# A change to a kernel

A Trainium2 kernel in raw Bass. Each change is traced through the code before it is run; then its result is given, and at the end why.

## The inputs

From the reference program:

~~~python
D_MODEL = 1024
BATCH = 1
SEQ = 256
DEPTH = 2
GRID_W = 64
CTX_LEN = 256
NA_HEADS = 8
NA_HEAD_DIM = 64
NA_WIDTH = NA_HEADS * NA_HEAD_DIM
NA_KR_MAX = 8
NA_KC = 16
SC_WIDTH = D_MODEL - NA_WIDTH
SC_CONV_W = 3
IN_WIDTH = 3 * NA_WIDTH + 3 * SC_WIDTH
CONF_CONV_W = 31
N_EXPERTS = 16
N_GROUPS = 4
EXPERTS_PER_GROUP = N_EXPERTS // N_GROUPS
TOP_K = 2
EXPERT_FF = 512
N_EVEN = (DEPTH + 1) // 2
N_ODD = DEPTH // 2
EPS = 1e-6
kernel_name = "hybrid_natten_shortconv_conformer_grouped_moe_dit"
SPLITS = [NA_WIDTH, 2 * NA_WIDTH, 3 * NA_WIDTH, 3 * NA_WIDTH + SC_WIDTH, 3 * NA_WIDTH + 2 * SC_WIDTH]
_drawn_inputs = setup_inputs
def setup_inputs(seed: int = 0) -> dict:
    key = jax.random.key(seed)
    ks = iter(jax.random.split(key, 32))
    nrm = lambda shape, s: jax.random.normal(next(ks), shape, jnp.float32) * s
    d = D_MODEL
    return {
        "x": nrm((BATCH, SEQ, d), 1.0),
        "c": nrm((BATCH, d), 1.0),
        "ctx": nrm((BATCH, CTX_LEN, d), 1.0),
        "c_ctx": nrm((d,), 1.0),
        "norm1_g": 1.0 + nrm((DEPTH, d), 0.02),
        "norm2_g": 1.0 + nrm((DEPTH, d), 0.02),
        "w_mod": nrm((DEPTH, d, 6 * d), 0.5 * d ** -0.5),
        "b_mod": nrm((DEPTH, 6 * d), 0.02),
        "na_w_in": nrm((N_EVEN, d, IN_WIDTH), d ** -0.5),
        "na_rpb": nrm((N_EVEN, NA_HEADS, 2 * NA_KR_MAX - 1, 2 * NA_KC - 1), 0.02),
        "sc_conv_w": nrm((N_EVEN, SC_CONV_W, SC_WIDTH), SC_CONV_W ** -0.5),
        "ab_w_out": nrm((N_EVEN, d, d), d ** -0.5),
        "cf_pw1_w": nrm((N_ODD, d, 2 * d), d ** -0.5),
        "cf_pw1_b": nrm((N_ODD, 2 * d), 0.02),
        "cf_dw_w": nrm((N_ODD, CONF_CONV_W, d), CONF_CONV_W ** -0.5),
        "cf_dw_b": nrm((N_ODD, d), 0.02),
        "cf_ln_g": 1.0 + nrm((N_ODD, d), 0.02),
        "cf_ln_b": nrm((N_ODD, d), 0.02),
        "cf_pw2_w": nrm((N_ODD, d, d), d ** -0.5),
        "cf_pw2_b": nrm((N_ODD, d), 0.02),
        "router_w": nrm((d, N_EXPERTS), d ** -0.5),
        "router_b": nrm((N_EXPERTS,), 0.01),
        "moe_w1": nrm((DEPTH, N_EXPERTS, d, EXPERT_FF), d ** -0.5),
        "moe_w3": nrm((DEPTH, N_EXPERTS, d, EXPERT_FF), d ** -0.5),
        "moe_w2": nrm((DEPTH, N_EXPERTS, EXPERT_FF, d), EXPERT_FF ** -0.5),
        "final_g": 1.0 + nrm((d,), 0.02),
    }
def setup_inputs(seed=0):
    import zlib
    import numpy as np
    out = dict(_drawn_inputs(seed))
    spreads = {}
    factors = {'na_rpb': 64.0,
     'cf_pw1_b': 5.407,
     'cf_ln_g': 16.992,
     'cf_ln_b': 7.218,
     'cf_pw2_b': 13.894,
     'final_g': 8.093}
    for name, (base, spread) in spreads.items():
        noise = np.random.default_rng([zlib.crc32(name.encode()), seed]).standard_normal(out[name].shape)
        drawn = base * np.exp(spread * noise) if base else spread * noise
        out[name] = __import__('jax').numpy.asarray(drawn.astype(out[name].dtype))
    for name, factor in factors.items():
        out[name] = (out[name] * factor).astype(out[name].dtype)
    return out
~~~

## The kernel

This version passes the check below. Parts that the changes do not touch are left out, as marked.

~~~python
from contextlib import ExitStack
from dataclasses import dataclass
import concourse.bass as bass
from concourse import mybir
F32 = mybir.dt.float32
F32R = mybir.dt.float32r
I32 = mybir.dt.int32
ALU = mybir.AluOpType
ACT = mybir.ActivationFunctionType
AX = mybir.AxisListType
P = 128
D = 1024
KC = D // P
SEQ = 256
CTX = 256
NT = SEQ // P
HALF = 512
# ... lines 18 to 26 left out
EXPERTS = 16
GROUPS = 4
PER_GROUP = EXPERTS // GROUPS
# ... lines 30 to 41 left out
QUAD = 32
QW = D // 4
C_ID, C_TRI, C_ROW = 0, P, 2 * P
# ... lines 45 to 47 left out
C_OFF = C_LOW + PER_GROUP ** 2
C_STACK = C_OFF + PER_GROUP ** 2
C_KEY = C_STACK + QUAD
C_FULL = C_KEY + EXPERTS
C_N = C_FULL + EXPERTS
R_C, R_CC, R_G, R_B, R_CONV, R_PW1, R_DWB, R_LNG, R_LNB = 0, 8, 16, 24, 40, 52, 68, 76, 84
R_N = 92
R_EARLY = R_CONV
# ... lines 56 to 61 left out
BW, BY, BX, BT, BG = (0, 1), (2, 3), (4, 5), 6, 7
# ... lines 63 to 100 left out
FIRST = first_stream()
SECOND = second_stream()
# ... lines 103 to 113 left out
SLOTS = 64
# ... lines 115 to 154 left out
        self.at = {u: n for n, u in enumerate(self.order)}
# ... lines 156 to 171 left out
MAIN = Plan([[("S", 0, (0,), (1,))],
# ... lines 173 to 177 left out
OVER = Plan([[("D", S_, (0,))],
# ... lines 179 to 184 left out
TURNS = max(MAIN.n_turns, OVER.n_turns)
BATCH_MAX = max(MAIN.batch_n + OVER.batch_n)
N_UNITS = MAIN.n_units
def ring_plan():
    slot, before, filled = {}, {}, {}
    held, fills = [None] * RING, [0] * RING
    def put(key, s, follows=None):
# ... lines 192 to 217 left out
class Pass:
    def __init__(self, L, i, sems, base):
        self.L, self.i, self.sems, self.base = L, i, sems, base
        self.plan = (MAIN, OVER)[i]
    def wait(self, eng, name, k):
        eng.wait_ge(self.sems[name], self.base * MAIN.total[name] + k)
    def sem(self, name):
        return self.sems[name]
# ... lines 226 to 239 left out
def program(nc, x, c, ctx, c_ctx, norm1_g, norm2_g, w_mod, b_mod, na_w_in, na_rpb, sc_conv_w, ab_w_out,
            cf_pw1_w, cf_pw1_b, cf_dw_w, cf_dw_b, cf_ln_g, cf_ln_b, cf_pw2_w, cf_pw2_b, router_w, router_b,
            moe_w1, moe_w3, moe_w2, final_g, consts, bias_scratch, mod_scratch, out):
    with ExitStack() as stack:
        def sb(name, shape, dt=F32):
            return stack.enter_context(nc.sbuf_tensor(name, shape, dt))
        def sem(name):
            return stack.enter_context(nc.semaphore(name))
        ring_at = nc.sbuf_base + 31 & ~31
        ring = sb("ring", [P, RING, UNIT])
        xres = sb("xres", [P, NT, D])
        mods_at = nc.sbuf_base
        mods = sb("mods", [P, 6 * D])
# ... lines 253 to 255 left out
        mrow = sb("mrow", [P, 2, QW])
        bmr_at = nc.sbuf_base
        bmr = sb("bmr", [P, 6, QW])
        gnr = sb("gnr", [P, 3, QW])
        cst = sb("cst", [P, C_N])
# ... lines 261 to 267 stand in the diff
        pair = sb("pair", [P, KC, QUAD])
        room = nc.sbuf_usable_end - nc.sbuf_base - 64
        arena = nc.sbuf_base + 31 & ~31
        sb("arena", [P, room // 4])
        def at(name, shape, kb, dt=F32, base=None):
            n = 4
            for s in shape[1:]:
                n *= s
            where = (arena if base is None else base) + int(kb * 1024)
            assert base is not None or int(kb * 1024) + n <= room, (name, kb, room)
            return nc.alloc_sbuf_tensor_at(name, shape, dt, offset=where)
# ... lines 279 to 283 left out
        hx = at("hx", [P, NT, D], 32)
# ... lines 285 to 297 stand in the diff
        klo = at("klo", [P, 4, SEQ + CTX], 24, F32R)
# ... lines 299 to 308 left out
        gated = at("gated", [P, 4, SEQ], 64.5)
        smx = sb("smx", [P, 3, 2])
        ytmp = at("ytmp", [P, 2, BLOCK], 30.5)
        htok = at("htok", [P, NT, D], 0)
        pick = at("pick", [P, NT, TURNS, 2, SLOTS], 0, F32R)
        xg = at("xg", [P, 2, KC, BATCH_MAX], 18)
        hthi = at("hthi", [P, NT, D], 30, F32R)
        htlo = at("htlo", [P, NT, D], 38, F32R)
        big = at("big", [P, NT, EXPERTS, EXPERTS], 46)
        order_of = at("order_of", [P, EXPERTS, EXPERTS], 48)
        gs = at("gs", [P, NT, EXPERTS], 49)
        wps = at("wps", [P, NT, EXPERTS], 49.125)
# ... lines 321 to 323 left out
        rt = at("rt", [P, 14, NT, EXPERTS], 55.5)
        pairs = at("pairs", [P, 2, NT * GROUPS, PER_GROUP ** 2], 58)
# ... lines 326 to 331 stand in the diff
        fThi = at("fThi", [P, KC, SEQ], 0, F32R)
# ... lines 333 to 339 left out
        dg = at("dg", [P, 2, SHIFTS, STEPS, QUAD], 34)
        urep = at("urep", [P, 3, SHIFTS, REP], 42)
        sThi = at("sThi", [P, KC, SEQ], 34, F32R)
# ... lines 343 to 349 stand in the diff
        ident = cst[:, C_ID:C_ID + P]
# ... lines 351 to 355 left out
        small_in = sem("small_in")
# ... lines 357 to 363 left out
        rows_clear = sem("rows_clear")
        mod_row = sem("mod_row")
# ... lines 366 to 381 left out
        squares = sem("squares")
        meansq = sem("meansq")
        root = sem("root")
        h_set = sem("h_set")
        h_T = sem("h_T")
        hT_rounded = sem("hT_rounded")
# ... lines 388 to 410 left out
        x_mixed = sem("x_mixed")
        vec = sem("vec")
        chosen = sem("chosen")
# ... lines 414 to 419 stand in the diff
        gate_set = sem("gate_set")
# ... lines 421 to 437 left out
        def main_pass(L):
            return Pass(L, 0, main_sems, L)
# ... lines 440 to 460 left out
        def _(eng):
# ... lines 462 to 529 left out
            def replicate(ch):
# ... lines 531 to 533 left out
                for s in range(SHIFTS // 2):
                    for g in range(SHIFTS):
                        eng.dma_start(urep[s * QUAD:(s + 1) * QUAD, ch % 3, g, :],
                                      uT[g * QUAD:(g + 1) * QUAD, ch, s:s + REP]).then_inc(rep_in[ch % 3], 16)
# ... lines 538 to 549 left out
        def _(eng):
            nc.gpsimd.memset(ones[:], 1.0).then_inc(ones_set, 1)
            nc.gpsimd.memset(rpbt[:], 0.0).then_inc(rpb_set, 1)
# ... lines 553 to 559 stand in the diff
               .then_inc(mod_bias_in, 16)
            for i, src in enumerate((norm2_g[0:1], norm1_g[1:2], norm2_g[1:2])):
                eng.dma_start(quads(gnr[:, i:i + 1, :]), src.rearrange("v (q n) -> q v n", q=4)).then_inc(mod_bias_in, 16)
            def mod_move(v):
                eng.wait_ge(mod_row, v - 1)
                eng.dma_start(mod_scratch[v].rearrange("(q n) -> q n", q=4),
                              mrow[0:P:QUAD, v % 2, :]).then_inc(mod_out[v % 2], 16)
# ... lines 567 to 569 left out
            def gate_fill(v):
                eng.wait_ge(mod_out[v % 2], 16 * (v // 2))
                for half in range(2):
                    eng.dma_start(g2h[half * SLOTS:(half + 1) * SLOTS, :],
                                  mod_scratch[v, half * HALF:(half + 1) * HALF].partition_broadcast(SLOTS)).then_inc(g2_in, 16)
# ... lines 575 to 579 left out
            eng.dma_start(bias_scratch, rpbt[:].unsqueeze(1).broadcast_to([HEADS * 7, GRID_W, P])).then_inc(rpb_out, 16)
            def load_bias(h):
                for t in range(NT):
                    for half in range(2):
                        src = bass.AP(tensor=bias_scratch.tensor, offset=(h * 7 + 3 - 2 * t - half) * GRID_W * P + GRID_W - 1,
                                      ap=[[P - 1, GRID_W], [GRID_W * P, ROWS], [1, GRID_W]])
# ... lines 586 to 592 stand in the diff
                load_bias(h)
            for v in range(2, 5):
# ... lines 595 to 604 left out
            eng.wait_ge(h_set, 2)
# ... lines 606 to 639 left out
        def _(eng):
# ... lines 641 to 648 left out
            def norm(n, srcs, dsts, ready=lambda i: None):
                for i, (s, d) in enumerate(zip(srcs, dsts)):
                    ready(i)
                    A.activation(d, s, ACT.Square, accum_out=stat[:, 0, i:i + 1]).then_inc(squares, 1)
                eng.wait_ge(meansq, n)
                A.activation(stat[:, 2, 0:len(srcs)], stat[:, 1, 0:len(srcs)], ACT.Sqrt).then_inc(root, 1)
# ... lines 655 to 742 left out
            def exp_of(n):
# ... lines 744 to 746 left out
                A.activation(prob[:, n % 2, :], ps[:, 4 + n % 2, :], ACT.Exp, bias=smx[:, 0, n % 2:n % 2 + 1],
                             accum_out=smx[:, 1, n % 2:n % 2 + 1]).then_inc(exped, 1)
# ... lines 749 to 753 left out
            for n in range(1, 16 + 2):
                if 2 <= n < 16:
                    exp_of(n)
                if 1 <= n <= 16:
# ... lines 758 to 763 left out
                    A.copy(probT[:, m % 4], ps[:, m % 2, :].rearrange("p (k n) -> p k n", k=4)).then_inc(probT_set, 1)
                if n >= 2 and (n - 2) % 4 == 3:
                    hp = (n - 2) // 4
                    eng.wait_ge(attended, 2 * (hp + 1))
                    A.copy(catHi[:, hp, :], ps[:, 2 + hp % 2, 0:SEQ]).then_inc(a_rounded, 1)
# ... lines 769 to 786 stand in the diff
                    def gathered(b, k0, ks, bank):
                        taken[0] += 1
                        n = plan.batch_n[b]
                        p.wait(eng, "g_made", taken[0])
                        A.copy(xg[:, b % 2, k0:k0 + ks, 0:n], ps[:, bank, 0:ks * n].rearrange("p (k n) -> p k n", k=ks)) \
                         .then_inc(p.sem("g_taken"), 1)
                    def spread_copy(m, a):
                        taken[0] += 1
                        p.wait(eng, "g_made", taken[0])
                        A.copy(spread[:, m % 2, a, :], ps[:, BG, 0:SEQ]).then_inc(p.sem("g_taken"), 1)
                    def silu_of(m):
                        it = plan.items[m]
                        p.wait(eng, "used", plan.at[m, "w3", 3, len(it.places) - 1] + 1)
# ... lines 800 to 891 left out
        def _(eng):
            V = nc.vector
            own = [0]
            def link(ins):
                own[0] += 1
                ins.then_inc(vec, 1)
                eng.wait_ge(vec, own[0])
# ... lines 899 to 935 left out
            def mod_sum(v):
                bank = mod_bank(v)
                if v in SUMMED:
                    eng.wait_ge(mod_summed, v - SUMMED[0] + 1)
                else:
                    eng.wait_ge(tensor_unit, KC * (v + 1 - len(SUMMED)))
                eng.wait_ge(mod_bias_in, 16 * (4 if v < 6 else 5))
                if v >= 4:
                    eng.wait_ge(mod_out[v % 2], 16 * (v // 2 - 1))
                row = mrow[:, v % 2, :]
                sums = V.tensor_tensor(row, ps[:, bank, 0:QW], bmr[:, (v - 2) % 4 if v < 6 else v - 6, :], ALU.add)
                if v in GAINS:
                    link(sums)
                    sums = V.scalar_tensor_tensor(out=row, in0=row, scalar=1.0, in1=gnr[:, GAINS.index(v), :], op0=ALU.add, op1=ALU.mult)
                sums.then_inc(mod_row, 1)
            def mean_eps(n, count):
                eng.wait_ge(squares, n)
                V.tensor_scalar(stat[:, 1, 0:count], stat[:, 0, 0:count], 1.0 / D, EPS, ALU.mult, ALU.add).then_inc(meansq, 1)
            def inv_root(n, count):
                eng.wait_ge(root, n)
# ... lines 956 to 961 stand in the diff
            def scaled(src, dst, t, i):
                V.tensor_scalar(dst[:, t, :], src[:, t, :], stat[:, 0, i:i + 1], None, ALU.mult).then_inc(x_normed, 1)
# ... lines 964 to 966 left out
            eng.wait_ge(squares, 4)
            V.tensor_scalar(stat[:, 1, 2:4], stat[:, 0, 2:4], 1.0 / D, EPS, ALU.mult, ALU.add).then_inc(meansq, 1)
            scaled(xres, hx, 1, 1)
            eng.wait_ge(root, 2)
# ... lines 971 to 1046 left out
            for n in range(5):
                if n < 4:
                    tile_done(eng, 24 + n)
                    V.tensor_tensor(gated[:, n, :], ps[:, n % 4, 0:SEQ], cvT[:, n, :], ALU.mult).then_inc(b_set, 1)
                if n:
                    eng.wait_ge(b_rounded, n)
                    V.tensor_tensor(catLo[:, 3 + n, :], gated[:, n - 1, :], catHi[:, 3 + n, :], ALU.subtract).then_inc(proj_vec, 1)
            for n in range(2, 16):
                bias_of(n)
                if n % 2 == 0 and n <= 12:
                    upto(24 + n // 2)
# ... lines 1058 to 1063 stand in the diff
                    V.tensor_tensor(catLo[:, hp, :], ps[:, 2 + hp % 2, 0:SEQ], catHi[:, hp, :], ALU.subtract).then_inc(a_rest, 1)
            eng.wait_ge(a_rounded, 4)
            V.tensor_tensor(catLo[:, 3, :], ps[:, 3, 0:SEQ], catHi[:, 3, :], ALU.subtract).then_inc(a_rest, 1)
            def mix(n, base, gate, tmp, extra=None):
# ... lines 1068 to 1075 left out
                V.tensor_tensor(xres[:, t, cols_], xres[:, t, cols_], tmp[:, n % 2, :], ALU.add).then_inc(x_mixed, 1)
            g1 = mods[:, 2 * D:3 * D]
            mod_filled(eng, 2)
            gain2 = mods[:, 4 * D:5 * D]
            for n in range(8):
# ... lines 1081 to 1083 left out
                if n == 0:
                    mod_sum(5)
                if n == 5:
                    mod_sum(6)
# ... lines 1088 to 1106 stand in the diff
                def grp(i):
                    return rt[:, i].rearrange("p t (g e) -> p t g e", e=PER_GROUP)
# ... lines 1109 to 1115 stand in the diff
                full = [P, NT * GROUPS, PER_GROUP, PER_GROUP]
                s_i = sel.unsqueeze(3).broadcast_to(full)
                s_j = sel.unsqueeze(2).broadcast_to(full)
# ... lines 1119 to 1133 left out
                link(V.tensor_tensor(q1, q1, low, ALU.mult))
                link(V.tensor_tensor(by_pair(q0), s_j, s_i, ALU.is_gt))
                link(V.tensor_tensor(q0, q0, q1, ALU.max))
                link(V.tensor_reduce(rt[:, T1].rearrange("p t (g e) -> p (t g) e", e=PER_GROUP), by_pair(q0), AX.X, ALU.add))
# ... lines 1138 to 1158 stand in the diff
                    cap = CAP[it.kind]
                    turns = it.turns * n
                    first = C_ROW + 1 + it.first
                    slot_no = cst[:, first:first + cap]
# ... lines 1163 to 1171 left out
                    shape = list(dst.shape)
                    V.tensor_tensor(dst, slot_no.unsqueeze(1).broadcast_to(shape), at_.unsqueeze(3).broadcast_to(shape), ALU.is_equal) \
                     .then_inc(p.sem("picked"), 1)
                def mark_from(p, i, half):
# ... lines 1176 to 1181 stand in the diff
                link(V.tensor_tensor(big[:, 0], order_of[:], number.unsqueeze(1).broadcast_to(square), ALU.mult))
                link(V.tensor_reduce(rt[:, W4, 0, :], big[:, 0], AX.X, ALU.add))
                V.tensor_copy(flag[:, L, 0:EXPERTS], rt[:, W4, 0, :]).then_inc(flag_set, 1)
                def sorted_of(dst, src):
                    link(V.tensor_tensor(big[:], order_of[:].unsqueeze(1).broadcast_to(both), src.unsqueeze(2).broadcast_to(both), ALU.mult))
# ... lines 1187 to 1194 stand in the diff
                link(V.tensor_reduce(rt[:, T2, 0, 0:1], rt[:, W4, 1, :], AX.X, ALU.max))
                V.tensor_copy(flag[:, L, EXPERTS:EXPERTS + 1], rt[:, T2, 0, 0:1]).then_inc(flag_set, 1)
                eng.wait_ge(g2_in, 32 * (L + 1))
                def run(p):
                    plan = p.plan
                    def hid_mul(m):
                        it = plan.items[m]
                        for a in range(it.turns):
                            p.wait(eng, "silu_set", it.turn + a + 1)
                            V.tensor_tensor(hid[:, a, :], silu[:, a, :], ps[:, BW[a], 2 * P:4 * P], ALU.mult).then_inc(p.sem("hid_set"), 1)
                    def y_scale(m):
                        it = plan.items[m]
                        p.wait(eng, "used", plan.at[m, "w2", 3, len(it.places) - 1] + 1)
                        for a in range(it.turns):
                            V.tensor_tensor(yg[:, a, :], ps[:, BY[a], :], g2h, ALU.mult).then_inc(p.sem("y_set"), 1)
# ... lines 1210 to 1214 left out
                    def add(m, i):
# ... lines 1216 to 1260 left out
            for t in range(NT):
                modulated(fh, t, mods[:, 0:D])
            for t in range(NT):
# ... lines 1264 to 1270 stand in the diff
            rest_second(6)
# ... lines 1272 to 1276 left out
            def stack(ch):
# ... lines 1278 to 1280 left out
                one = cst[:, C_STACK:C_STACK + QUAD].unsqueeze(1).unsqueeze(1).broadcast_to(full)
# ... lines 1282 to 1303 left out
            eng.wait_ge(root, 5)
            link(V.reciprocal(vB[:], rB[:]))
            for q in range(4):
                V.tensor_tensor(cT[:, 2 * q:2 * q + 2, :], cT[:, 2 * q:2 * q + 2, :],
                                vB[:].unsqueeze(1).broadcast_to(wide), ALU.mult).then_inc(centred, 1)
            for q in range(4):
                eng.wait_ge(s_rounded, q + 1)
                V.tensor_tensor(sTlo[:, 2 * q:2 * q + 2, :], sT[:, 2 * q:2 * q + 2, :], sThi[:, 2 * q:2 * q + 2, :],
                                ALU.subtract).then_inc(s_rest, 1)
# ... lines 1313 to 1315 left out
            for n in range(8):
# ... lines 1317 to 1328 stand in the diff
            eng.wait_ge(final_in, 16)
            for t in range(NT):
                V.scalar_tensor_tensor(out=fh[:, t, :], in0=xres[:, t, :], scalar=stat[:, 0, t:t + 1], in1=mods[:, 0:D],
                                       op0=ALU.mult, op1=ALU.mult).then_inc(out_set, 1)
        @block.tensor
        def _(eng):
# ... lines 1335 to 1348 left out
            def mods_before(u, most=None):
                while mod_units and mod_units[0][0] < u and most != 0:
# ... lines 1351 to 1356 stand in the diff
            eng.wait_ge(consts_in, 16)
            eng.wait_ge(early_in, 16 * 4)
            T.transpose(ps[:, 4, 0:R_EARLY], early[:], cst[0:R_EARLY, C_ID:C_ID + R_EARLY]).then_inc(rows_T, 1)
# ... lines 1360 to 1367 left out
            T.transpose(ps[:, 5, 0:R_N - R_EARLY], stage[:], cst[0:R_N - R_EARLY, C_ID:C_ID + R_N - R_EARLY]).then_inc(rows_T, 1)
# ... lines 1369 to 1489 left out
            def score(n):
# ... lines 1491 to 1493 left out
                head = slice(lo, lo + DH)
# ... lines 1495 to 1500 stand in the diff
                if n % 4 == 0 and hp >= 2:
# ... lines 1502 to 1526 left out
            for n in range(16 + 1):
                if n + 2 < 16:
                    score(n + 2)
                if n < 16:
# ... lines 1531 to 1539 left out
                    for q in range(4):
                        ins = T.transpose(ps[:, n % 2, q * P:(q + 1) * P], prob[:, n % 2, q * P:(q + 1) * P], ident)
# ... lines 1542 to 1547 stand in the diff
                if n and n % 2 == 0:
                    if n in (2, 6):
# ... lines 1550 to 1558 left out
            def after_mix(base, x0):
                def free(n):
                    if n - base >= 4:
                        eng.wait_ge(x_mixed, x0 + n - base - 3)
                return free
            for i in range(3):
                block_right(lambda k, part, t: (catHi, catLo)[part][:, k, t * P:(t + 1) * P], range(NT), four,
# ... lines 1566 to 1599 stand in the diff
                    bank_at = {}
                    def bank_free(bank):
                        if bank in bank_at:
                            p.wait(eng, "g_taken", bank_at[bank])
                        made[0] += 1
                        bank_at[bank] = made[0]
                    def gather(b, k0, ks, bank):
                        n, first, turns = plan.batch_n[b], plan.batches[b][0].turn, plan.batch_n[b] // SLOTS
                        bank_free(bank)
                        for k in range(k0, k0 + ks):
# ... lines 1610 to 1615 stand in the diff
                        return made[0]
                    def turn_spread(m, a):
                        p.wait(eng, "picked", len(plan.marks) + plan.picked[plan.items[m].batch])
                        bank_free(BG)
                        for t in range(NT):
                            sel = pick[:, t, plan.items[m].turn + a].rearrange("p h c -> p (h c)").bitcast(F32)
                            ins = T.transpose(ps[:, BG, t * P:(t + 1) * P], sel, ident)
                        ins.then_inc(p.sem("g_made"), 1)
                    spread_at = {}
                    def spread_one(m, i):
                        it = plan.items[m]
                        x, t = it.subs[i]
                        if i == 0:
                            p.wait(eng, "y_rest", it.turn + it.turns)
                            p.wait(eng, "g_taken", spread_at[m])
# ... lines 1631 to 1685 left out
                    def third(m):
# ... lines 1687 to 1691 left out
                        for q in range(4):
# ... lines 1693 to 1699 left out
                            for a in range(it.turns):
                                for half in range(2):
                                    for x, u in enumerate(units):
                                        lo = half * SLOTS + x * width
                                        o = q % 2 * P + q // 2 * SLOTS + x * width
                                        ins = T.matmul(ps[lo:lo + width, BY[a], :], hidT[:, a, o:o + width],
                                                       raw[:, p.slot(u), half * HALF:(half + 1) * HALF], start=(q == 0), stop=(q == 3))
# ... lines 1707 to 1712 stand in the diff
                        if m:
# ... lines 1714 to 1719 stand in the diff
                        else:
                            eng.wait_ge(mod_row, (6, 10)[L])
# ... lines 1722 to 1724 left out
                    third(m - 1)
# ... lines 1726 to 1732 stand in the diff
                with eng.If(over > 0):
                    main_pass(L).wait(eng, "added", MAIN.n_added)
# ... lines 1735 to 1744 left out
            for t in range(NT):
                eng.wait_ge(h_set, 2 + t + 1)
# ... lines 1747 to 1802 left out
            npj = 0
            for b in range(4):
                eng.wait_ge(unit_done, done_count(SECOND_AT[done_n - SECOND_W + 1]))
                for t in range(NT):
                    if npj >= 4:
                        eng.wait_ge(x_mixed, 8 + npj - 3)
                    dst = ps[:, npj % 4, 0:BLOCK]
                    for k in range(KC):
# ... lines 1811 to 1820 left out
                        if npj == 1 and k == 3:
# ... lines 1822 to 1829 stand in the diff
MASK_AT = {8: (0, 1, 2), 9: (3, 4), 10: (5,), 12: (6,), 14: (7,)}
def mod_bank(v):
    return 6 + v % 2 if v < 7 else BX[v % 2]
# ... lines 1833 to 1850 left out
def shape_constants():
# ... lines 1852 to 1869 left out
    k[:, C_STACK:C_STACK + QUAD] = np.tile(np.eye(QUAD), (P // QUAD, 1))
# ... lines 1871 to 1891 left out
~~~

## The check

Each version is built for the chip and then run in the instruction-level simulator with its race detector on. The run must end, and the outputs must be finite and agree with the reference within bounds. A version can fail by a data race, a semaphore race, a deadlock, NaN or inf, wrong values, a read of memory that it has not written, or a refusal by the build. The simulator fills memory that was never written with NaN and refuses most reads of bytes that still belong to an earlier tile. The race detector takes semaphore waits and drains, with what follows from them, as order. Queue order serves between TensorE's matmuls and transposes, except in the row-tile case below; on another engine it does not order a compute instruction's write after an earlier compute instruction's read, whatever the distance. It also counts as data races, when nothing orders them, two engines on one PSUM bank and 32-partition quadrant, reads included; two matmuls from different row tiles of one tiling mode into one bank and quadrant; and two Pool instructions in which different Q7 cores both read or both write the same 16 partitions, the cores being counted from each operand's start partition. A wait on an engine's compute instruction covers its earlier compute instructions. Most reads of SBUF or PSUM bytes last written under another tensor's name are refused, padding included.

## Change 1, to the kernel above

~~~diff
--- before.py
+++ after.py
@@ -261,7 +261,9 @@
         ones = sb("ones", [P, P])
         cols = sb("cols", [P, R_N])
         wq = sb("wq", [P, D // QUAD, STEPS])
-        rw = sb("rw", [P, KC, EXPERTS])
+        rw = sb("rw", [P, KC, QUAD])
+        shcol = sb("shcol", [P, 2, 4])
+        shlog = sb("shlog", [P, EXPERTS])
         rb = sb("rb", [P, EXPERTS])
         stat = sb("stat", [P, 3, 4])
         flag = sb("flag", [P, 2, EXPERTS + 1], I32)
@@ -285,13 +287,14 @@
         hc = at("hc", [P, NT, D], 40)
         ctxt = at("ctxt", [P, NT, D], 52)
         early = at("early", [R_EARLY, P], 0)
-        stage = at("stage", [R_N - R_EARLY, P], 68.625)
+        stage = at("stage", [R_N - R_EARLY, P], 48.5)
         early_rows = at("early_rows", [P, 2, QW], 20)
         smod = at("smod", [P, 2 * KC, 2], 68.5)
         xT = (at("xT", [P, KC, SEQ], 60), at("ctxT", [P, KC, SEQ], 0, base=mods_at))
         dwsort = at("dwsort", [STEPS, SHIFTS * D], 8, base=mods_at)
         rpbt = at("rpbt", [HEADS * 7, P], 48)
-        mod_acc = (at("mod_acc0", [P, D], 64.25), at("mod_acc1", [P, D], 69.15625))
+        mod_acc = (at("mod_acc0", [P, D], 64.25), at("mod_acc1", [P, D], 68.65625))
+        shrow = (at("shrow0", [P, P], 0), at("shrow1", [P, P], 24.25))
         kT = at("kT", [P, 4, SEQ + CTX], 32)
         vv = at("vv", [P, 4, NA], 40)
         khi = at("khi", [P, 4, SEQ + CTX], 8, F32R)
@@ -326,6 +329,7 @@
         hidT = at("hidT", [P, 2, 2 * P], 57.5)
         junk = at("junk", [P, NT, D], 16)
         hTr = at("hTr", [P, KC, SEQ], 60)
+        part = at("part", [P, NT, P], 68)
         yg = at("yg", [P, 2, HALF], 60)
         yhi = at("yhi", [P, 2, HALF], 64, F32R)
         ylo = at("ylo", [P, 2, HALF], 68, F32R)
@@ -343,7 +347,7 @@
         sTlo = at("sTlo", [P, KC, SEQ], 42, F32R)
         sT = at("sT", [P, KC, SEQ], 16)
         fh = at("fh", [P, NT, D], 45)
-        cs = at("cs", [P, KC, 2, SEQ], 57)
+        cs = at("cs", [P, KC, 2, SEQ], 56)
         cT = cs[:, :, 0, :]
         ytmp2 = at("ytmp2", [P, 2, BLOCK], 8)
         ps = stack.enter_context(nc.psum_tensor("ps", [P, 8, HALF], F32))
@@ -414,6 +418,12 @@
         ht_rounded = sem("ht_rounded")
         ht_rest = sem("ht_rest")
         g2_in = sem("g2_in")
+        gained_set = sem("gained_set")
+        hTr_set = sem("hTr_set")
+        hTr_vec = sem("hTr_vec")
+        logits_set = sem("logits_set")
+        shift_pe = sem("shift_pe")
+        shift_vec = sem("shift_vec")
         route_pe = sem("route_pe")
         route_act = sem("route_act")
         flag_set = sem("flag_set")
@@ -553,7 +563,8 @@
             nc.gpsimd.memset(pair[:], 0.0).then_inc(rows_clear, 1)
             nc.gpsimd.memset(bmr[:], 0.0).then_inc(rows_clear, 1)
             nc.gpsimd.memset(gnr[:], 0.0).then_inc(rows_clear, 1)
-            eng.wait_ge(rows_clear, 3)
+            nc.gpsimd.memset(rw[:], 0.0).then_inc(rows_clear, 1)
+            eng.wait_ge(rows_clear, 4)
             def quads(tile):
                 return tile[0:P:QUAD]
             eng.dma_start(quads(bmr[:, 0:4, :]), b_mod[0, 2 * D:6 * D].rearrange("(v q n) -> q v n", v=4, q=4)) \
@@ -586,7 +597,7 @@
                         dst = bias[half * GRID_W:(half + 1) * GRID_W, h, t, :].rearrange("p (r c) -> p r c", r=ROWS)
                         eng.dma_start(dst, src).then_inc(bias_in[h], 16)
             eng.dma_start(cst[:, P:], consts[:, P:]).then_inc(small_in, 16)
-            eng.dma_start(rw[:], router_w.rearrange("(k p) n -> p k n", p=P)).then_inc(small_in, 16)
+            eng.dma_start(rw[:, :, 0:EXPERTS], router_w.rearrange("(k p) n -> p k n", p=P)).then_inc(small_in, 16)
             eng.dma_start(rb[:], router_b.partition_broadcast(P)).then_inc(small_in, 16)
             eng.wait_ge(rpb_out, 16)
             for h in range(HEADS):
@@ -769,18 +780,26 @@
             round_upto(len(dense_units))
             def experts(L):
                 table(ACT.Sqrt)
-                norm(3 + 2 * L, [xres[:, 0], xres[:, 1]], [junk[:, 0], junk[:, 1]], lambda t: eng.wait_ge(x_mixed, 8 * L + 7 + t))
+                for t in range(NT):
+                    eng.wait_ge(x_mixed, 8 * L + 7 + t)
+                    A.activation(junk[:, t], xres[:, t], ACT.Square, accum_out=stat[:, 0, t:t + 1]).then_inc(squares, 1)
+                def turned(t, a):
+                    eng.wait_ge(h_T, 8 + 8 * L + 2 * t + a + 1)
+                    A.copy(hTr[:, 4 * a:4 * a + 4, t * P:(t + 1) * P],
+                           ps[:, 2 * t + a, :].rearrange("p (k n) -> p k n", k=4)).then_inc(hTr_set, 1)
+                turned(0, 0)
+                eng.wait_ge(meansq, 3 + 2 * L)
+                A.activation(stat[:, 2, 0:NT], stat[:, 1, 0:NT], ACT.Sqrt).then_inc(root, 1)
+                turned(0, 1)
                 table(ACT.Sigmoid)
                 for t in range(NT):
-                    for a in range(2):
-                        n = 8 + 8 * L + 2 * t + a
-                        eng.wait_ge(h_T, n + 1)
-                        A.copy(hTr[:, 4 * a:4 * a + 4, t * P:(t + 1) * P],
-                               ps[:, 2 * t + a, :].rearrange("p (k n) -> p k n", k=4)).then_inc(hT_rounded, 1)
+                    eng.wait_ge(route_pe, 5 * L + t + 1)
+                    A.copy(part[:, t, :], ps[:, PART_BANKS[t], 0:P]).then_inc(route_act, 1)
+                eng.wait_ge(logits_set, 2 * L + 2)
+                A.activation(rt[:, 0], rt[:, 8], ACT.Sigmoid).then_inc(route_act, 1)
                 for t in range(NT):
+                    eng.wait_ge(h_set, 4 * L + t + 1)
                     A.copy(hthi[:, t, :], htok[:, t, :]).then_inc(ht_rounded, 1)
-                eng.wait_ge(route_pe, 2 * L + 1)
-                A.activation(rt[:, 0].rearrange("p t n -> p (t n)"), ps[:, BG, 0:NT * EXPERTS], ACT.Sigmoid).then_inc(route_act, 1)
                 def run(p):
                     plan = p.plan
                     taken = [0]
@@ -956,6 +975,16 @@
                 link(V.reciprocal(stat[:, 0, 0:count], stat[:, 2, 0:count]))
             def gained(dst, t, gain):
                 link(V.tensor_tensor(dst[:, t, :], xres[:, t, :], gain, ALU.mult))
+            def gained_tokens(t):
+                V.tensor_tensor(htok[:, t, :], xres[:, t, :], gain2, ALU.mult).then_inc(gained_set, 1)
+            def shift_step(L, i):
+                eng.wait_ge(shift_pe, 3 * L + i + 1)
+                if i == 0:
+                    V.tensor_copy(shcol[:], ps[:, SHIFT_BANK, 0:2 * P].rearrange("p (h q r) -> p h q r", h=2, q=4)[:, :, :, 0]).then_inc(shift_vec, 1)
+                elif i == 1:
+                    V.tensor_copy(shrow[L][:], ps[:, SHIFT_BANK, 2 * P:2 * P + 1].broadcast_to([P, P])).then_inc(shift_vec, 1)
+                else:
+                    V.tensor_copy(shlog[:], ps[:, SHIFT_BANK, 3 * P:3 * P + EXPERTS]).then_inc(shift_vec, 1)
             def modulated(dst, t, shift):
                 V.scalar_tensor_tensor(out=dst[:, t, :], in0=dst[:, t, :], scalar=stat[:, 0, t:t + 1], in1=shift,
                                        op0=ALU.mult, op1=ALU.add).then_inc(h_set, 1)
@@ -1058,6 +1087,8 @@
                 normalised(n)
                 if n == 2:
                     mod_sum(4)
+                if n in (4, 6, 8):
+                    shift_step(0, n // 2 - 2)
                 if n % 4 == 2 and n > 2:
                     hp = n // 4 - 1
                     eng.wait_ge(a_rounded, hp + 1)
@@ -1088,19 +1119,23 @@
                 if n == 6:
                     mod_filled(eng, 4)
                     eng.wait_ge(x_mixed, 7)
-                    gained(htok, 0, gain2)
+                    gained_tokens(0)
             def experts(L):
                 eng.wait_ge(x_mixed, 8 * (L + 1))
-                gained(htok, 1, gain2)
+                gained_tokens(1)
                 mean_eps([6, 10][L], 2)
                 inv_root([3, 6][L], 2)
+                for a in range(2):
+                    eng.wait_ge(h_T, 8 + 8 * L + 2 + a + 1)
+                    V.tensor_copy(hTr[:, 4 * a:4 * a + 4, P:2 * P], ps[:, 2 + a, :].rearrange("p (k n) -> p k n", k=4)).then_inc(hTr_vec, 1)
                 mod_filled(eng, 6 * L + 3)
+                eng.wait_ge(gained_set, 2 * L + 2)
+                modulated(htok, 0, mods[:, 3 * D:4 * D])
+                eng.wait_ge(route_pe, 5 * L + 3)
+                eng.wait_ge(shift_vec, 3 * L + 3)
                 for t in range(NT):
-                    modulated(htok, t, mods[:, 3 * D:4 * D])
-                mod_sum((7, 11)[L])
-                for t in range(NT):
-                    eng.wait_ge(ht_rounded, 2 * L + t + 1)
-                    V.tensor_tensor(htlo[:, t, :], htok[:, t, :], hthi[:, t, :], ALU.subtract).then_inc(ht_rest, 1)
+                    V.scalar_tensor_tensor(out=rt[:, 8, t, :], in0=ps[:, 0, t * EXPERTS:(t + 1) * EXPERTS], scalar=stat[:, 0, t:t + 1],
+                                           in1=shlog[:], op0=ALU.mult, op1=ALU.add).then_inc(logits_set, 1)
                 (SCO, SEL, PAIR, GRP, EQ, W4, ONE, RANK, T1, GSEL, GATE, POS, RR, T2) = range(14)
                 def r(i, n=EXPERTS):
                     return rt[:, i, :, 0:n]
@@ -1109,7 +1144,7 @@
                 def by_pair(tile):
                     return tile.rearrange("p n (i j) -> p n i j", i=PER_GROUP)
                 sco = r(SCO)
-                eng.wait_ge(route_act, L + 1)
+                eng.wait_ge(route_act, 3 * L + 3)
                 eng.wait_ge(small_in, 48)
                 link(V.tensor_tensor(r(SEL), sco, rb[:].unsqueeze(1).broadcast_to([P, NT, EXPERTS]), ALU.add))
                 sel = rt[:, SEL].rearrange("p t (g e) -> p (t g) e", e=PER_GROUP)
@@ -1138,21 +1173,16 @@
                 link(V.tensor_scalar(r(GSEL), r(T1), 1.5, None, ALU.is_lt))
                 one_b = rt[:, ONE, :, 0:GROUPS].unsqueeze(3).broadcast_to([P, NT, GROUPS, PER_GROUP])
                 V.tensor_tensor(grp(GSEL), grp(GSEL), one_b, ALU.mult).then_inc(chosen, 1)
+                modulated(htok, 1, mods[:, 3 * D:4 * D])
                 eng.wait_ge(chosen, L + 1)
-                link(V.tensor_tensor(r(T1), r(GSEL), sco, ALU.mult))
-                link(V.tensor_reduce(r(T2, 1), r(T1), AX.X, ALU.add))
-                link(V.reciprocal(r(EQ, 1), r(T2, 1)))
-                link(V.tensor_tensor(r(GATE), r(T1), r(EQ, 1).broadcast_to([P, NT, EXPERTS]), ALU.mult))
-                eng.wait_ge(route_pe, 2 * L + 2)
-                cnt = ps[:, BT, 0:3 * EXPERTS]
+                eng.wait_ge(route_pe, 5 * L + 4)
+                cnt = ps[:, BT, 0:2 * EXPERTS]
                 key, rank = rt[:, RR, 0, :], rt[:, RR, 1, :]
                 square = [P, EXPERTS, EXPERTS]
                 both = [P, NT, EXPERTS, EXPERTS]
                 number = cst[:, C_ROW:C_ROW + EXPERTS]
-                link(V.scalar_tensor_tensor(out=r(POS), in0=cnt[:, 0:2 * EXPERTS].rearrange("p (t n) -> p t n", t=NT), scalar=1.0,
+                link(V.scalar_tensor_tensor(out=r(POS), in0=cnt.rearrange("p (t n) -> p t n", t=NT), scalar=1.0,
                                             in1=r(GSEL), op0=ALU.add, op1=ALU.mult))
-                link(V.scalar_tensor_tensor(out=key, in0=cnt[:, 2 * EXPERTS:3 * EXPERTS], scalar=float(EXPERTS),
-                                            in1=cst[:, C_KEY:C_KEY + EXPERTS], op0=ALU.mult, op1=ALU.add))
                 def mark(p, i, of, half):
                     m, n = p.plan.marks[i]
                     it = p.plan.items[m]
@@ -1176,6 +1206,9 @@
                     for i in range(i, len(p.plan.marks)):
                         mark(p, i, wps, half)
                 mark(main_pass(L), 0, r(POS), 0)
+                eng.wait_ge(route_pe, 5 * L + 5)
+                link(V.scalar_tensor_tensor(out=key, in0=ps[:, 2, 0:EXPERTS], scalar=float(EXPERTS),
+                                            in1=cst[:, C_KEY:C_KEY + EXPERTS], op0=ALU.mult, op1=ALU.add))
                 link(V.tensor_tensor(big[:, 0], key.unsqueeze(1).broadcast_to(square), key.unsqueeze(2).broadcast_to(square), ALU.is_gt))
                 link(V.tensor_reduce(rank, big[:, 0], AX.X, ALU.add))
                 link(V.tensor_tensor(order_of[:], rank.unsqueeze(1).broadcast_to(square), number.unsqueeze(2).broadcast_to(square), ALU.is_equal))
@@ -1187,8 +1220,16 @@
                     link(V.tensor_reduce(dst, big[:], AX.X, ALU.add))
                 sorted_of(wps[:], r(POS))
                 mark_from(main_pass(L), 1, 0)
+                for t in range(NT):
+                    eng.wait_ge(ht_rounded, 2 * L + t + 1)
+                    V.tensor_tensor(htlo[:, t, :], htok[:, t, :], hthi[:, t, :], ALU.subtract).then_inc(ht_rest, 1)
+                link(V.tensor_tensor(r(T1), r(GSEL), sco, ALU.mult))
+                link(V.tensor_reduce(r(T2, 1), r(T1), AX.X, ALU.add))
+                link(V.reciprocal(r(EQ, 1), r(T2, 1)))
+                link(V.tensor_tensor(r(GATE), r(T1), r(EQ, 1).broadcast_to([P, NT, EXPERTS]), ALU.mult))
                 sorted_of(gs[:], r(GATE))
                 mark_from(main_pass(L), 0, 1)
+                mod_sum((7, 11)[L])
                 link(V.tensor_tensor(big[:, 0], order_of[:], key.unsqueeze(1).broadcast_to(square), ALU.mult))
                 link(V.tensor_reduce(rt[:, W4, 0, :], big[:, 0], AX.X, ALU.add))
                 link(V.tensor_tensor(rt[:, W4, 1, :], rt[:, W4, 0, :], cst[:, C_FULL:C_FULL + EXPERTS], ALU.is_gt))
@@ -1264,7 +1305,7 @@
                 rest_second(t + 1)
                 for a in range(2):
                     n = 12 + 2 * t + a
-                    eng.wait_ge(hT_rounded, n - 8 + 1)
+                    eng.wait_ge(hT_rounded, n - 12 + 1)
                     hi = fThi[:, 4 * a:4 * a + 4, t * P:(t + 1) * P]
                     lo = fTlo[:, 4 * a:4 * a + 4, t * P:(t + 1) * P]
                     V.tensor_tensor(lo, ps[:, 2 * t + a, :].rearrange("p (k n) -> p k n", k=4), hi, ALU.subtract).then_inc(hT_rest, 1)
@@ -1317,12 +1358,14 @@
                 if n == 2:
                     rest_second(W_SECOND)
                 mix(n, PROJ["pw2"], mods[:, 2 * D:3 * D], ytmp2, pbB)
+                if n in (0, 2, 4):
+                    shift_step(1, n // 2)
                 if n == 1:
                     mod_sum(10)
                 if n == 6:
                     mod_filled(eng, 10)
                     eng.wait_ge(x_mixed, 15)
-                    gained(htok, 0, gain2)
+                    gained_tokens(0)
             experts(1)
             mean_eps(12, 2)
             inv_root(7, 2)
@@ -1351,6 +1394,8 @@
                     v, k = mod_units[0][1:]
                     if k == 0 and v >= 4:
                         eng.wait_ge(mod_row, v - 3)
+                    if k == 0 and mod_bank(v) == SHIFT_BANK:
+                        eng.wait_ge(shift_vec, 3)
                     mod_unit(mod_bank(v))
                     if most is not None:
                         most -= 1
@@ -1495,6 +1540,23 @@
                 rows = slice(t * P, (t + 1) * P)
                 three(ps[:, 4 + n % 2, :], qhi[head, hp, rows], qlo[head, hp, rows], khi[head, hp, :], klo[head, hp, :],
                       True, True).then_inc(scores, 1)
+            def shift_step(L, i):
+                if i == 0:
+                    eng.wait_ge(mod_row, (3, 8)[L])
+                    for h in range(2):
+                        ins = T.transpose(ps[:, SHIFT_BANK, h * P:(h + 1) * P], mrow[:, 1, h * P:(h + 1) * P], ident)
+                elif i == 1:
+                    eng.wait_ge(small_in, 48)
+                    eng.wait_ge(shift_vec, 3 * L + 1)
+                    for k in range(KC):
+                        q = k % 4
+                        ins = T.matmul(ps[q * QUAD:(q + 1) * QUAD, SHIFT_BANK, 2 * P:2 * P + 1], rw[:, k, :],
+                                       shcol[:, k % 2, k // 2:k // 2 + 1], start=(k < 4), stop=(k >= 4))
+                else:
+                    eng.wait_ge(shift_vec, 3 * L + 2)
+                    ins = T.matmul(ps[:, SHIFT_BANK, 3 * P:3 * P + EXPERTS], shrow[L][:], cst[:, C_STACK:C_STACK + EXPERTS],
+                                   start=True, stop=True)
+                ins.then_inc(shift_pe, 1)
             def attend(n):
                 hp, t = n // 4, n // 2 % 2
                 eng.wait_ge(probT_set, n + 2)
@@ -1542,6 +1604,8 @@
                     ins.then_inc(prob_T, 1)
                 if n < 16:
                     mods_before(FIRST.index(("mod", 7, 0)), 1)
+                if n in (3, 5, 7):
+                    shift_step(0, (n - 3) // 2)
                 if n == 16:
                     eng.wait_ge(a_rest, 3)
                     out_part(0, (0, 1, 2), False, False)
@@ -1566,34 +1630,47 @@
                             after_mix(PROJ["out"], 0))
             def idle_products(n):
                 for _ in range(n):
-                    T.matmul(ps[:, 2, :], ident, cst[:, C_ROW:C_ROW + HALF], start=True, stop=True)
-            def counts(bank, c, tri, one):
-                n = one.shape[-1]
-                T.matmul(ps[:, bank, c:c + 2 * n].rearrange("p (t n) -> p t n", t=2), tri, one, start=True, stop=False)
-                T.matmul(ps[:, bank, c + n:c + 2 * n], ones[:], one[:, 0, :], start=False, stop=True)
-                T.matmul(ps[:, bank, c + 2 * n:c + 3 * n], ones[:], one[:, 0, :], start=True, stop=False)
-                return T.matmul(ps[:, bank, c + 2 * n:c + 3 * n], ones[:], one[:, 1, :], start=False, stop=True)
+                    T.matmul(ps[:, 3, :], ident, cst[:, C_ROW:C_ROW + HALF], start=True, stop=True)
             def experts(L):
-                mods_before(len(FIRST) if L == 0 else len(FIRST) + len(SECOND))
-                for t in range(NT):
-                    eng.wait_ge(h_set, 4 * L + t + 1)
+                limit = len(FIRST) if L == 0 else len(FIRST) + len(SECOND)
+                def turned(t):
+                    eng.wait_ge(gained_set, 2 * L + t + 1)
                     for a in range(2):
                         for k in range(4):
                             ins = T.transpose(ps[:, 2 * t + a, k * P:(k + 1) * P],
                                               htok[:, t, (4 * a + k) * P:(4 * a + k + 1) * P], ident)
                         ins.then_inc(h_T, 1)
+                def logit_parts(t):
+                    for k in range(KC):
+                        q = k % 4
+                        ins = T.matmul(ps[q * QUAD:(q + 1) * QUAD, PART_BANKS[t], 0:P], rw[:, k, :], hTr[:, k, t * P:(t + 1) * P],
+                                       start=(k < 4), stop=(k >= 4))
+                    ins.then_inc(route_pe, 1)
+                turned(0)
+                mods_before(limit, 3)
+                turned(1)
                 eng.wait_ge(small_in, 48)
                 eng.wait_ge(mod_row, 5)
+                eng.wait_ge(hTr_set, 2 * L + 2)
+                logit_parts(0)
+                mods_before(limit, 2)
+                eng.wait_ge(hTr_vec, 2 * L + 2)
+                logit_parts(1)
+                eng.wait_ge(route_act, 3 * L + 2)
                 for t in range(NT):
-                    eng.wait_ge(hT_rounded, 8 * L + 2 * t + 2)
-                    for k in range(KC):
-                        ins = T.matmul(ps[:, BG, t * EXPERTS:(t + 1) * EXPERTS], hTr[:, k, t * P:(t + 1) * P], rw[:, k, :],
-                                       start=(k == 0), stop=(k == KC - 1))
+                    ins = T.matmul(ps[:, 0, t * EXPERTS:(t + 1) * EXPERTS], part[:, t, :], cst[:, C_STACK:C_STACK + EXPERTS],
+                                   start=True, stop=True)
                 ins.then_inc(route_pe, 1)
+                mods_before(limit)
                 idle_products(2)
                 eng.wait_ge(chosen, L + 1)
-                counts(BT, 0, cst[:, C_TRI:C_TRI + P], rt[:, 9, :, :]).then_inc(route_pe, 1)
-                idle_products(2 + L)
+                one = rt[:, 9, :, :]
+                n = EXPERTS
+                T.matmul(ps[:, BT, 0:2 * n].rearrange("p (t n) -> p t n", t=2), cst[:, C_TRI:C_TRI + P], one, start=True, stop=False)
+                T.matmul(ps[:, BT, n:2 * n], ones[:], one[:, 0, :], start=False, stop=True).then_inc(route_pe, 1)
+                T.matmul(ps[:, 2, 0:n], ones[:], one[:, 0, :], start=True, stop=False)
+                T.matmul(ps[:, 2, 0:n], ones[:], one[:, 1, :], start=False, stop=True).then_inc(route_pe, 1)
+                idle_products(1)
                 def run(p):
                     plan = p.plan
                     made = [0]
@@ -1610,6 +1687,9 @@
                             dst = ps[:, bank, (k - k0) * n:(k - k0 + 1) * n].rearrange("p (a c) -> p a c", c=SLOTS)
                             for t in range(NT):
                                 sel = pick[:, t, first:first + turns, 0, :]
+                                if b == 0:
+                                    ins = T.matmul(dst, htok[:, t, k * P:(k + 1) * P], sel.bitcast(F32), start=(t == 0), stop=(t == NT - 1))
+                                    continue
                                 T.matmul(dst, hthi[:, t, k * P:(k + 1) * P], sel, start=(t == 0), stop=False)
                                 ins = T.matmul(dst, htlo[:, t, k * P:(k + 1) * P], sel, start=False, stop=(t == NT - 1))
                         ins.then_inc(p.sem("g_made"), 1)
@@ -1707,6 +1787,7 @@
                             ins.then_inc(p.sem("used"), len(units))
                     ready = {}
                     p.wait(eng, "picked", plan.picked[0])
+                    eng.wait_ge(h_set, 4 * L + 2)
                     gather(0, 0, 4, BG)
                     ready[0] = gather(0, 4, 4, BT)
                     for m in range(plan.n):
@@ -1714,6 +1795,7 @@
                             hid_turned(m - 1)
                         if m in plan.gather_in:
                             p.wait(eng, "picked", plan.picked[plan.gather_in[m]])
+                            eng.wait_ge(ht_rest, 2 * (L + 1))
                         first_two(m)
                         if m:
                             third(m - 1)
@@ -1726,7 +1808,6 @@
                     spread_one(m - 1, 0)
                     spread_one(m - 1, 1)
                     p.wait(eng, "added", plan.n_added - 4)
-                eng.wait_ge(ht_rest, 2 * (L + 1))
                 run(main_pass(L))
                 eng.wait_ge(flag_set, 2 * L + 2)
                 over = eng.value_load(flag[0:1, L, EXPERTS:EXPERTS + 1], min_val=0, max_val=1)
@@ -1822,8 +1903,12 @@
                             mods_before(SECOND_U + SECOND.index(("mod", 11, 0)), 1)
                     ins.then_inc(w_used if t == NT - 1 else proj, 1)
                     npj += 1
+                    if npj in (1, 3, 5):
+                        shift_step(1, npj // 2)
                 done_n += DENSE
             experts(1)
+PART_BANKS = (BG, BT)
+SHIFT_BANK = 6
 WARM = (14, 16)
 GAINS = (4, 7, 10)
 SUM_AFTER = {13: 2, 21: 3}
~~~

### Trace

1. The hunks, in order.
- SBUF names: `rw` grows from 16 to 32 columns (+512 B); `shcol` (32 B) and `shlog` (64 B) are new.
- Arena: `stage` 68.625 to 48.5, `mod_acc1` 69.15625 to 68.65625, new `shrow` at 0 and 24.25, new `part` at 68, `cs` 57 to 56.
- Semaphores: `gained_set`, `hTr_set`, `hTr_vec`, `logits_set`, `shift_pe`, `shift_vec`.
- Pool: memset of `rw`, wait raised to 4; the `rw` DMA fills columns 0:16.
- Scalar `experts`: squares and root inlined, `turned`, `part` copies, sigmoid from `rt[:, 8]`, `hthi` copies moved last.
- Vector: `gained_tokens`, `shift_step` at n = 4, 6, 8 and 0, 2, 4; logits; `htlo`, gates and `mod_sum(7/11)` moved late; `hT_rounded` base minus 4.
- Tensor: a new wait in `mods_before`; `shift_step`; `experts` rewritten; batch 0 gathers from `htok`; `ht_rest` wait moved.
- Constants: `PART_BANKS = (7, 6)`, `SHIFT_BANK = 6`.

2. Space. The arena loses 608 B. The highest printed end falls from 73.15625 KiB to 72.65625 KiB, 512 B less. `cs` ends at 72, `ylo` at 72, `part` at 69. Some arena tensors are left out, so no total can be formed. `rpbt` ends at 48.5, where `stage` starts, and `smod` ends at 68.625, below `mod_acc1`. No printed clash here.

3. Shift arithmetic. Shift chunk v = 3 (v = 9 in layer 1) sits in `mrow[:, 1]`, and `mod_row` 3 and 8 are past both. The transpose puts shift[256q + 128h + p] at column 128h + 32q, so `shcol[:, k % 2, k // 2]` is chunk k = 2q + h. The matmuls put 32 rows in each quadrant, and rows 16..31 are zero through the memset of `rw`. Starts for k < 4 fall in four different quadrants, and the Trainium skill's PSUM page clears bits per bank and quadrant, so they do not disturb each other. `C_STACK` is a tiled identity, so the last product sums the quadrants. The values are right.

4. Does the attention loop itself block on the shift steps? Tensor n = 3 waits `mod_row` 3, raised by `mod_sum(4)` at vector n = 2. Vector n = 4 waits `shift_pe` 1, issued at tensor n = 3. Tensor n = 5 waits `shift_vec` 1; vector n = 6 waits `shift_pe` 2; tensor n = 7 waits `shift_vec` 2; vector n = 8 waits `shift_pe` 3. `mods_before(..., 1)` runs 16 times for n < 16, which is 8 units of v = 5 and 8 of v = 6. v = 6, k = 0 then falls at n = 8 and its wait on `shift_vec` 3 is met by vector n = 8. For v = 6 the new wait closes.

5. Which other chunks meet `if k == 0 and mod_bank(v) == SHIFT_BANK: eng.wait_ge(shift_vec, 3)`? `mod_bank` gives `6 + v % 2 if v < 7`: v = 0, 2, 4 and 6 all map to bank 6. The construction of `mod_units` is left out. The line just above, in the same loop, reads `if k == 0 and v >= 4: eng.wait_ge(mod_row, v - 3)`. For v = 4 that is `mod_row` 1, the reader of v = 2 in the same bank. A guard at 4 suggests that 4 is the first chunk needing it and that smaller v are in the list too. `SUM_AFTER = {13: 2, 21: 3}` names only 2 and 3 as summed elsewhere. With those two, `mod_sum(4)` waits `tensor_unit` at KC * 3, the units of v = 0, 1 and 4, so v = 4 runs as tensor units.

6. Follow v = 4, k = 0. The Tensor queue waits `shift_vec` 3. The third increment comes from vector n = 8, after `shift_pe` 3, which Tensor issues at n = 7. Tensor step 0 needs `mod_row` 3, and vector raises that in `mod_sum(4)` at n = 2, after all eight units of v = 4. Tensor therefore waits on an increment that needs its own later instructions. If v = 0 is in the list, the same wait stands near the start of the kernel. No other increment of `shift_vec` is printed, so this is a cycle.

7. Banks in `experts`. `turned(0)` writes banks 0 and 1 after `gained_set`, behind `x_mixed` 7. `turned(1)` writes 2 and 3 after `x_mixed` 8. Parts go to bank 7, then to bank 6 after `mod_row` 5. Logits go to bank 0 after `route_act` 3L + 2, which covers Scalar's reads of banks 0 and 1. `ps[:, 2]` and the idle products in bank 3 follow `hTr_vec`. Counts in `BT` follow the copy of part 1. All are ordered.

8. Counts. `route_pe` rises five times per layer: parts 1 and 2, logits 3, counts 4, key 5. `route_act` rises three times. `h_T` is unchanged. `hT_rounded` no longer gets four increments in layer 0, so `n - 12 + 1` fits.

9. Who owns the `htok` bytes? `htok` is at 0 and covers 0 to 8 KiB. `pick` is also at 0, with `1024 * TURNS` bytes. Formerly `htlo` was formed before any mark, so `htok` was dead by then. Now `mark(main_pass(L), 0, r(POS), 0)` writes `pick` with no wait on `ht_rounded`, while Scalar's `A.copy(hthi[:, t, :], htok[:, t, :])` waits only for `h_set`. Nothing orders that read with the mark's write. Later `htlo` reads `htok` bytes last written as `pick`, and Tensor's batch 0 reads `htok` too. This is a second real fault, met in `experts(0)`.

10. Weighing. Step 9 rests almost wholly on printed lines and rules out a pass: a data race first, a refused read after it. Step 6 comes earlier in execution and stops the kernel before `experts(0)`. It rests on v = 4 (or 0) being in `mod_units`, which the `v >= 4` guard and the unit counts support, though the list itself is left out. The forecast is a deadlock on `shift_vec`, with the `pick` and `htok` race as the alternative.

Verdict before the run: it deadlocks (chance of passing: 3 in 100).

### Result

The version failed with a data race.

~~~text
RaceCondition: Single-core race (core 0)
WRITE(pick_85) without proper synchronization with prior op READ(htok_84) which is Activation instruction #162, but this WRITE is only synchronized with Activation instructions through #161.
Prior Instruction I-4059 : ACT TensorCopy wait:S[h_set]>=1 out=[dt.float32r@hthi_87_set:[[2048, 128], [1, 1024]]] in=[dt.float32@htok_84_set:[[2048, 128], [1, 1024]]]  update:S[ht_rounded]++1
Current Instruction I-5549 : DVE TensorTensor wait:S[vec]>=76 out=[dt.float32r@pick_85_set:[[4608, 128], [2304, 2], [128, 2], [1, 64]]] in=[dt.float32@cst_set+257:[[932, 128], [0, 2], [0, 2], [1, 64]], dt.float32@rt_96_set+356:[[448, 128], [16, 2], [4, 2], [0, 64]]] op=AluOpType.is_equal  update:S[moe_picked]++1
~~~

## Trying a fix

Step 9 found this: `WRITE(pick_85)` is the Vector mark through `moe_picked`, `READ(htok_84)` is Scalar's `hthi` copy, both at arena 0. Live modulated tokens must leave `pick`'s range; gained tokens may stay. OVER's batch 0 also needs its surviving `hthi` and `htlo`.

~~~diff
--- before.py
+++ after.py
@@ -313,5 +313,6 @@
         smx = sb("smx", [P, 3, 2])
         ytmp = at("ytmp", [P, 2, BLOCK], 30.5)
-        htok = at("htok", [P, NT, D], 0)
+        gtok = at("gtok", [P, NT, D], 0)
+        htok = at("htok", [P, NT, D], 60)
         pick = at("pick", [P, NT, TURNS, 2, SLOTS], 0, F32R)
         xg = at("xg", [P, 2, KC, BATCH_MAX], 18)
@@ -977,5 +978,5 @@
                 link(V.tensor_tensor(dst[:, t, :], xres[:, t, :], gain, ALU.mult))
             def gained_tokens(t):
-                V.tensor_tensor(htok[:, t, :], xres[:, t, :], gain2, ALU.mult).then_inc(gained_set, 1)
+                V.tensor_tensor(gtok[:, t, :], xres[:, t, :], gain2, ALU.mult).then_inc(gained_set, 1)
             def shift_step(L, i):
                 eng.wait_ge(shift_pe, 3 * L + i + 1)
@@ -986,6 +987,7 @@
                 else:
                     V.tensor_copy(shlog[:], ps[:, SHIFT_BANK, 3 * P:3 * P + EXPERTS]).then_inc(shift_vec, 1)
-            def modulated(dst, t, shift):
-                V.scalar_tensor_tensor(out=dst[:, t, :], in0=dst[:, t, :], scalar=stat[:, 0, t:t + 1], in1=shift,
+            def modulated(dst, t, shift, src=None):
+                src = dst if src is None else src
+                V.scalar_tensor_tensor(out=dst[:, t, :], in0=src[:, t, :], scalar=stat[:, 0, t:t + 1], in1=shift,
                                        op0=ALU.mult, op1=ALU.add).then_inc(h_set, 1)
             def scaled(src, dst, t, i):
@@ -1131,6 +1133,6 @@
                 mod_filled(eng, 6 * L + 3)
                 eng.wait_ge(gained_set, 2 * L + 2)
-                modulated(htok, 0, mods[:, 3 * D:4 * D])
                 eng.wait_ge(route_pe, 5 * L + 3)
+                modulated(htok, 0, mods[:, 3 * D:4 * D], gtok)
                 eng.wait_ge(shift_vec, 3 * L + 3)
                 for t in range(NT):
@@ -1174,5 +1176,5 @@
                 one_b = rt[:, ONE, :, 0:GROUPS].unsqueeze(3).broadcast_to([P, NT, GROUPS, PER_GROUP])
                 V.tensor_tensor(grp(GSEL), grp(GSEL), one_b, ALU.mult).then_inc(chosen, 1)
-                modulated(htok, 1, mods[:, 3 * D:4 * D])
+                modulated(htok, 1, mods[:, 3 * D:4 * D], gtok)
                 eng.wait_ge(chosen, L + 1)
                 eng.wait_ge(route_pe, 5 * L + 4)
@@ -1639,5 +1641,5 @@
                         for k in range(4):
                             ins = T.transpose(ps[:, 2 * t + a, k * P:(k + 1) * P],
-                                              htok[:, t, (4 * a + k) * P:(4 * a + k + 1) * P], ident)
+                                              gtok[:, t, (4 * a + k) * P:(4 * a + k + 1) * P], ident)
                         ins.then_inc(h_T, 1)
                 def logit_parts(t):
@@ -1688,5 +1690,5 @@
                             for t in range(NT):
                                 sel = pick[:, t, first:first + turns, 0, :]
-                                if b == 0:
+                                if b == 0 and plan is MAIN:
                                     ins = T.matmul(dst, htok[:, t, k * P:(k + 1) * P], sel.bitcast(F32), start=(t == 0), stop=(t == NT - 1))
                                     continue
~~~

`htok` takes 60 to 68 KiB only after `route_pe` 5L + 3, when Tensor has finished with `hTr`. `yg` and `yhi` follow batch 0's reads. The gained tokens at 0 have their last read before the linked POS step, ahead of the first mark. No count changes and the printed arena end stays. The risk is an unprinted tensor in 60 to 68 or a later fault hidden by this race; a pass is more likely than not. Chance of passing: 73 in 100.

The patched version passed the check.

The pass confirms that, with the live tokens outside `pick`'s bytes, marks no longer conflict with their readers, and that no unprinted tensor in 60 to 68 KiB raised a fault. The patch cures it; it was not run on a chip. It gives up the overlap of token tile 0's modulation with the logit products. `and plan is MAIN` mends the overflow pass's batch 0, but no run tested that hunk alone, and none printed shows that the overflow branch was taken.

## Why change 1 failed

The deciding rule is about storage. Two tensors over the same bytes need every read of the first's contents ordered before the second's writes over the bytes read.

Before the change, Vector waited `ht_rounded` and formed `htlo` ahead of every mark, which ordered Scalar's reads. The change moved that block after `mark_from(main_pass(L), 1, 0)`. Vector's latest Scalar wait became `eng.wait_ge(route_act, 3 * L + 3)`, and the `hthi` copies come after that sigmoid.

A chip would be harmed (not run). The Trainium skill's overview calls unsynchronised access by two engines to one memory a real hazard. By the code, batch 0's matmuls would also read mask values as tokens, whatever the timing.

The trace in hindsight. Step 10 went wrong in ranking. Step 9 had the exact pair and the lost protection almost wholly from printed lines, yet it was put behind step 6, which needed v = 4 or v = 0 in `mod_units`.

Steps 5 and 6 inferred that membership from `if k == 0 and v >= 4` and from a guess that `SUMMED` has two entries. A guard's threshold does not show that the list holds its first value, and chunks can be issued outside `mods_before`. The run reached a mark in `experts(0)`, past all three layer-0 shift steps, and the patched version passes with `eng.wait_ge(shift_vec, 3)` unchanged, so that deadlock is false. Step 4's split into eight units of v = 5 and eight of v = 6 was likewise assumed.

Step 9's further faults, `htlo` and batch 0 reading `htok` after `pick` overwrote it, are absent from the patched version, where `htok` lies at 60 KiB and, of the two token tensors, only `gtok` shares bytes with `pick`.

To carry over. When a change moves a tensor's readers later, adds a reader, or moves a write over its bytes earlier, list every tensor placed over those bytes and check that each write there is still ordered after every read of the old contents. Rank a fault proved by printed lines above one that needs an unseen list.
